# A change to a kernel

A Trainium2 kernel in Tile. Each change is traced through the code before it is run; then its result is given, and at the end why.

## The inputs

From the reference program:

~~~python
D_MODEL = 1024
BATCH = 1
SEQ = 1024
DEPTH = 1
HEAD_DIM = 64
CONV_HEADS = 4
ATTN_HEADS = 8
SGU_HEADS = 4
CONV_W = CONV_HEADS * HEAD_DIM
ATTN_W = ATTN_HEADS * HEAD_DIM
SGU_W = SGU_HEADS * HEAD_DIM
D_MIX = CONV_W + ATTN_W + SGU_W
D_IN_PROJ = 3 * CONV_W + 3 * ATTN_W + 2 * SGU_W
CONV_WIDTH = 3
Q_BLOCK = 128
CHUNK = 128
D_FF = 4 * D_MODEL
PLE_DIM = 256
EPS = 1e-6
kernel_name = "hybrid_conv_stickbreak_sgu_block"
_drawn_inputs = setup_inputs
def setup_inputs(seed: int = 0) -> dict:
    key = jax.random.key(seed)
    ks = jax.random.split(key, 17)
    def nrm(k, shape, scale):
        return jax.random.normal(k, shape, jnp.float32) * scale
    def gain(k, shape):
        return 1.0 + 0.05 * jax.random.normal(k, shape, jnp.float32)
    return {
        "x": nrm(ks[0], (BATCH, SEQ, D_MODEL), 1.0),
        "p": nrm(ks[1], (DEPTH, BATCH, SEQ, PLE_DIM), 1.0),
        "norm1_g": gain(ks[2], (DEPTH, D_MODEL)),
        "w_in": nrm(ks[3], (DEPTH, D_MODEL, D_IN_PROJ), D_MODEL ** -0.5),
        "conv_w": nrm(ks[4], (DEPTH, CONV_WIDTH, CONV_W), CONV_WIDTH ** -0.5),
        "q_norm_g": gain(ks[5], (DEPTH, HEAD_DIM)),
        "k_norm_g": gain(ks[6], (DEPTH, HEAD_DIM)),
        "sgu_norm_g": gain(ks[7], (DEPTH, SGU_W)),
        "sgu_w": nrm(ks[8], (DEPTH, SGU_HEADS, CHUNK, CHUNK), CHUNK ** -0.5),
        "sgu_b": gain(ks[9], (DEPTH, SGU_HEADS, CHUNK)),
        "w_out": nrm(ks[10], (DEPTH, D_MIX, D_MODEL), D_MIX ** -0.5),
        "norm2_g": gain(ks[11], (DEPTH, D_MODEL)),
        "w_ff1": nrm(ks[12], (DEPTH, D_MODEL, D_FF), D_MODEL ** -0.5),
        "w_ff2": nrm(ks[13], (DEPTH, D_FF, D_MODEL), D_FF ** -0.5),
        "norm3_g": gain(ks[14], (DEPTH, D_MODEL)),
        "w_ple_gate": nrm(ks[15], (DEPTH, D_MODEL, D_MODEL), D_MODEL ** -0.5),
        "w_ple_proj": nrm(ks[16], (DEPTH, PLE_DIM, D_MODEL), PLE_DIM ** -0.5),
    }
def setup_inputs(seed=0):
    import zlib
    import numpy as np
    out = dict(_drawn_inputs(seed))
    spreads = {}
    factors = {'q_norm_g': 5.839, 'k_norm_g': 5.822, 'sgu_norm_g': 5.89, 'sgu_b': 4.35, 'norm3_g': 35.417}
    for name, (base, spread) in spreads.items():
        noise = np.random.default_rng([zlib.crc32(name.encode()), seed]).standard_normal(out[name].shape)
        drawn = base * np.exp(spread * noise) if base else spread * noise
        out[name] = __import__('jax').numpy.asarray(drawn.astype(out[name].dtype))
    for name, factor in factors.items():
        out[name] = (out[name] * factor).astype(out[name].dtype)
    return out
~~~

## The kernel

This version passes the check below. Parts that the changes do not touch are left out, as marked.

~~~python
from contextlib import ExitStack
import concourse.bass as bass
import concourse.tile as tile
from concourse import mybir
from concourse._compat import with_exitstack
F32 = mybir.dt.float32
F32R = mybir.dt.float32r
AF = mybir.ActivationFunctionType
ALU = mybir.AluOpType
AX = mybir.AxisListType
P = 128
T = 1024
D = 1024
KT = D // P
HT = 512
HD = 64
PLE = 256
FT = 16
EPS = 1e-6
STAGES = 7
WBUFS = 20
SLOTS = 56
LATE = {"w": 22, "raw": 4, "sum": 6, "tmp": 12, "R": 2}
KC = 8
WARM = 8
UNITS = [(0, 3), (3, 3), (6, 2)]
@with_exitstack
def hybrid_block(ctx: ExitStack, tc: tile.TileContext, a: dict):
    nc = tc.nc
    PSUM = bass.MemoryType.PSUM
    const = ctx.enter_context(tc.tile_pool(name="const", bufs=1))
    small = ctx.enter_context(tc.tile_pool(name="small", bufs=4))
    sp = ctx.enter_context(tc.tile_pool(name="sp", bufs=SLOTS))
    dram = ctx.enter_context(tc.tile_pool(name="dram", bufs=1, space=bass.MemoryType.DRAM))
    front = ExitStack()
    wp = front.enter_context(tc.tile_pool(name="wp", bufs=WBUFS))
    stp = front.enter_context(tc.tile_pool(name="stp", bufs=STAGES))
    tp = front.enter_context(tc.tile_pool(name="tp", bufs=6))
    ps_mm = front.enter_context(tc.tile_pool(name="ps_mm", bufs=2, space=PSUM))
    ps_z = front.enter_context(tc.tile_pool(name="ps_z", bufs=2, space=PSUM))
    ps_tr = front.enter_context(tc.tile_pool(name="ps_tr", bufs=3, space=PSUM))
    ps_av = front.enter_context(tc.tile_pool(name="ps_av", bufs=1, space=PSUM))
    n_of = [0]
    def name(s):
        n_of[0] += 1
        return f"{s}_{n_of[0]}"
    def slot(s, dt=F32, shape=(P, HT)):
        return sp.tile(list(shape), dt, tag="slot", name=name(s))
    def stage(src, cols=HT, queue=nc.sync):
        t = stp.tile([P, HT], F32, tag="stage", name=name("stage"))[:, :cols]
        queue.dma_start(t, src)
        return t
    def pair(s, shape=(P, HT)):
        return slot(s + "_hi", F32R, shape), slot(s + "_lo", F32R, shape)
    def halves(s, dt=F32, shape=(P, HT)):
        return [slot(s, dt, shape) for _ in range(2)]
    def tmp(s, dt=F32, shape=(P, HT)):
        return tp.tile(list(shape), dt, tag="tmp", name=name(s))
    def half_tmp(s, shape=(P, 256)):
        return tp.tile(list(shape), F32, tag="half", name=name(s), bufs=3)
    def bank(pool, s):
        return pool.tile([P, HT], F32, tag=pool.name, name=name(s))
    av_bank = bank(ps_av, "av")
    av_of, turn_of = [0], [0]
    def wide_bank(s):
        turn_of[0] ^= 1
        return bank((ps_mm, ps_z)[turn_of[0]], s)
    half = [slice(0, HT), slice(HT, T)]
    def block(t):
        return t // 4, slice(t % 4 * P, (t % 4 + 1) * P)
    ones = const.tile([P, P], F32, name="ones")
    nc.gpsimd.memset(ones, 1.0)
    warm = bank(ps_tr, "warm")
    for _ in range(WARM):
        nc.tensor.matmul(warm[:, :P], ones, ones, start=True, stop=True)
    ident_r = const.tile([P, P], F32R, name="ident")
    ident = ident_r.bitcast(F32)
    nc.gpsimd.memset(ident, 0.0)
    nc.gpsimd.affine_select(out=ident_r, in_=ident, pattern=[[-1, P]], base=0,
                            channel_multiplier=1, compare_op=ALU.not_equal, fill=1.0)
    below = const.tile([P, P], F32R, name="below")
    nc.gpsimd.memset(below.bitcast(F32), 0.0)
    nc.gpsimd.affine_select(out=below, in_=below.bitcast(F32), pattern=[[-1, P]], base=0,
                            channel_multiplier=1, compare_op=ALU.is_gt, fill=-2.0 ** 60)
    mhalf = const.tile([P, 8], F32, name="mhalf")
    nc.gpsimd.memset(mhalf, -0.5)
    def load_const(key, shape):
        t = const.tile(list(shape), F32, name=f"c_{key}")
        nc.gpsimd.dma_start(t, a[key])
        return t
    g1 = load_const("g1", [P, KT])
    g2 = load_const("g2", [P, KT])
    g3 = load_const("g3", [P, KT])
    minus_g3 = const.tile([P, KT], F32, name="minus_g3")
    nc.vector.tensor_scalar_mul(minus_g3, g3, -1.0)
    gq = load_const("gq", [P, 1])
    gk = load_const("gk", [P, 1])
    last_hi, last_power = [None], [None]
    def split(src, hi, lo, scale=None, low=nc.vector):
        if scale is None:
            last_hi[0] = nc.scalar.copy(hi, src)
            low.tensor_tensor(out=lo, in0=src, in1=hi, op=ALU.subtract)
        else:
            nc.scalar.activation(hi, src, AF.Copy, scale=scale)
            nc.vector.scalar_tensor_tensor(out=lo, in0=src, scalar=scale, in1=hi,
                                           op0=ALU.mult, op1=ALU.subtract)
    def load_w(src, cols, low=nc.vector):
        st = stage(src, cols)
        hi = wp.tile([P, 384], F32R, tag="w", name=name("whi"))
        lo = wp.tile([P, 384], F32R, tag="w", name=name("wlo"))
        split(st, hi[:, :cols], lo[:, :cols], low=low)
        return hi, lo
    def load_units(src):
        out = []
        for u0, n in UNITS:
            hi, lo = load_w(src[:, u0 * P:(u0 + n) * P], n * P)
            out += [(hi[:, i * P:(i + 1) * P], lo[:, i * P:(i + 1) * P]) for i in range(n)]
        return out
    def product(ps, terms, first=True, last=True):
        for i, ((lh, ll), (rh, rl)) in enumerate(terms):
            nc.tensor.matmul(ps, lh, rh, start=first and i == 0, stop=False)
            nc.tensor.matmul(ps, lh, rl, start=False, stop=False)
            done = nc.tensor.matmul(ps, ll, rh, start=False, stop=last and i == len(terms) - 1)
        return done
    def cols(parts, sl):
        return parts[0][:, sl], parts[1][:, sl]
    def power_mhalf(out, in_, n):
        last_power[0] = nc.gpsimd.tensor_tensor(out=out, in0=in_, in1=mhalf[:, :n], op=ALU.pow)
    def square_sum(acc, src, first, eng=nc.gpsimd):
        if first:
            nc.scalar.activation(acc, src, AF.Square)
        else:
            sq = tmp("sq")
            nc.scalar.activation(sq, src, AF.Square)
            eng.tensor_tensor(out=acc, in0=acc, in1=sq, op=ALU.add)
    def mean_square(acc, s):
        ps = bank(ps_tr, "ms_ps")
        for t in range(4):
            nc.tensor.matmul(ps[:, 2 * t:2 * t + 2], acc[:, t * P:(t + 1) * P], ones[:, :2],
                             start=True, stop=True)
        ms = small.tile([P, 4], F32, tag=f"ms{s}", name=name("ms"), bufs=1)
        nc.vector.tensor_scalar(out=ms, in0=ps.rearrange("p (t two) -> p t two", two=2)[:, :4, 0],
                                scalar1=1.0 / D, scalar2=EPS, op0=ALU.mult, op1=ALU.add)
        r = small.tile([P, 4], F32, tag=f"r{s}", name=name("r"), bufs=1)
        power_mhalf(r, ms, 4)
        return ms, r
    def spread(r, R):
        diag = slot("diag", shape=(P, 4, P))
        nc.vector.tensor_tensor(
            out=diag, in0=ident.unsqueeze(1).broadcast_to([P, 4, P]),
            in1=r.unsqueeze(2).broadcast_to([P, 4, P]), op=ALU.mult)
        ps = bank(ps_tr, "R_ps")
        nc.tensor.matmul(ps, ones, diag.rearrange("p t c -> p (t c)"), start=True, stop=True)
        nc.scalar.copy(R, ps)
        return R
    def root_spread(acc, s, R):
        return spread(mean_square(acc, s)[1], R)
    S1 = halves("S1")
    xn = [[None, None] for _ in range(KT)]
    ms1e, r1, r1h = [], [], []
    def normalize(h):
        for k in range(KT):
            xt = stage(a["xT"][k * P:(k + 1) * P, half[h]])
            xn[k][h] = pair("xn")
            split(xt, *xn[k][h], scale=g1[:, k:k + 1])
            square_sum(S1[h], xt, k == 0, nc.vector)
            yield 1
    def root(h):
        ms, r = mean_square(S1[h], f"1{h}")
        r1h.append(r)
        nc.vector.tensor_scalar_mul(ms, ms, EPS)
        for t in range(4):
            ms1e.append(ms[:, t:t + 1])
            r1.append(r[:, t:t + 1])
    attn_scope = ExitStack()
    at = attn_scope.enter_context(tc.tile_pool(name="at", bufs=2))
    lo_p, hi_p = slice(0, HD), slice(HD, P)
    emitted, waiting = [0], []
    def later(units, piece):
        waiting.append((emitted[0] + units, piece))
    def stream(*gens):
        for g in gens:
            for units in g:
                emitted[0] += units
                yield units
                while waiting and waiting[0][0] <= emitted[0]:
                    units = waiting.pop(0)[1]()
                    emitted[0] += units
                    yield units
        while waiting:
            yield waiting.pop(0)[1]()
    def take(gen, units):
        while units > 0:
            got = next(gen, None)
            if got is None:
                return
            units -= got
            yield got
    def weave(first, first_total, second, second_total):
        done = [0, 0]
        while True:
            if done[0] * second_total <= done[1] * first_total:
                got = next(first, None)
                if got is None:
                    return
                done[0] += got
            else:
                done[1] += next(second, 1000)
    w_sums = dram.tile([4, 512, 2048], F32, name="w_sums")
    PIECES = 4
    PASSES = [((0, "A21"), (2, "A11")), ((1, "A11"), (3, "A12")), ((0, "+A22"), (2, "+A21")),
              ((1, "+S1"), (3, "+S2"))]
    LAG = {"A": 0, "+A": 1, "+S1": 2, "+S2": 3}
    def block_sums(i, behind):
        with tc.issue_after(behind[0].ins), tc.issue_after(behind[1].ins):
            for to, what in PASSES[i % 4]:
                piece = i // 4 - LAG[what if what[:2] == "+S" else what[:-2]]
                if not 0 <= piece < PIECES:
                    continue
                of, rows = what[-3:].strip("+"), slice(piece * P, (piece + 1) * P)
                if of[0] == "S":
                    src = w_sums[int(of[1]) - 1]
                else:
                    src = a["w_ff2"][2 * (int(of[1]) - 1) + int(of[2]) - 1]
                    src = src.rearrange("c j p n -> (c j p n)").rearrange("(r n) -> r n", n=2048)
                if what[0] == "+":
                    nc.gpsimd.dma_start(w_sums[to, rows], src[rows], accum_op=ALU.add,
                                        max_dma_last_dim=2048)
                else:
                    nc.scalar.dma_start(w_sums[to, rows], src[rows])
    def w_block(key, of, *at):
        return a[key][(2 * (int(of[1]) - 1) + int(of[2]) - 1, *at)]
    STEPS = [((0, "A21"), (2, "A11")), ((0, "+A22"), (1, "A11")), ((2, "+A21"), (1, "+S1")),
             ((3, "A12"), (3, "+S2"))]
    def block_step(step, sums, blocks, copies):
        for to, what in STEPS[step]:
            of = what.strip("+")
            src = sums(int(of[1]) - 1) if of[0] == "S" else blocks(of)
            if what[0] == "+":
                nc.gpsimd.dma_start(sums(to), src, accum_op=ALU.add, max_dma_last_dim=2048)
            else:
                copies.dma_start(sums(to), src)
    EARLY = 3
    u_sums = dram.tile([EARLY, 4, P, HT], F32, name="u_sums")
    up_step = iter(range(4 * EARLY))
    def up_sums(behind_add, behind_copy):
        i = next(up_step, None)
        if i is not None:
            with tc.issue_after(behind_add.ins), tc.issue_after(behind_copy.ins):
                block_step(i % 4, lambda to: u_sums[i // 4, to],
                           lambda of: w_block("w_ff1", of, i // 4), nc.scalar)
    last_pool, last_act = [None], [None]
    summed = []
    heads = {}
    y_kept = []
    y_dram = dram.tile([6, 2, P, HT], F32, name="y_dram")
    def project(pr):
        wk = [load_w(a["w_qkv"][pr, k], 384, nc.gpsimd if pr and k % 2 == 0 else nc.vector)
              for k in range(KT)]
        QS = [[None, None], [None, None]]
        KH = [[None, None], [None, None]]
        KL = [[None, None], [None, None]]
        V = [None] * 4
        heads[pr] = QS, KH, KL, V
        for t in range(KT):
            th, ts = block(t)
            if t % 4 == 0:
                for hh, other in enumerate((hi_p, lo_p)):
                    KL[hh][th] = slot("KL", F32R)
                    nc.gpsimd.memset(KL[hh][th][other].bitcast(F32), 0.0)
                for hh in range(2):
                    QS[hh][th] = slot("QS", F32R)
                    KH[hh][th] = slot("KH", F32R)
            ps = bank(ps_mm, "qkv_ps")[:, :384]
            for k0 in range(0, KT, 2):
                product(ps, [(cols(xn[k][th], ts), wk[k]) for k in (k0, k0 + 1)],
                        k0 == 0, k0 == KT - 2)
                yield 18
            sq = half_tmp("qk_sq", (P, 4, HD + 1))
            nc.scalar.copy(sq[:, :, HD], ms1e[t].broadcast_to([P, 4]))
            nc.scalar.activation(sq[:, :, :HD], ps[:, :256].rearrange("p (h d) -> p h d", d=HD),
                                 AF.Square, scale=HD ** -0.5)
            ss = small.tile([P, 4], F32, tag="ss", name=name("ss"))
            nc.vector.tensor_reduce(out=ss, in_=sq, axis=AX.X, op=ALU.add)
            rs = small.tile([P, 4], F32, tag="rs", name=name("rs"))
            power_mhalf(rs, ss, 4)
            if t % 2 == 0:
                qk = tp.tile([P, 2, 256], F32, tag="qk", name=name("qk"), bufs=2)
            nc.vector.tensor_tensor(
                out=qk[:, t % 2].rearrange("p (h d) -> p h d", d=HD),
                in0=ps[:, :256].rearrange("p (h d) -> p h d", d=HD),
                in1=rs.unsqueeze(2).broadcast_to([P, 4, HD]), op=ALU.mult)
            if t % 2 == 0:
                V[t // 2] = slot("V", F32R, (P, 2, 2, 2, HD))
            v = V[t // 2][:, t % 2]
            split(ps[:, 256:].rearrange("p (h d) -> p h d", d=HD), v[:, :, 0], v[:, :, 1], scale=r1[t])
            if t % 2 == 1:
                later(72, lambda t=t, qk=qk: turn_qk(heads[pr], t, qk))
    def turn_qk(head, t, qk):
        QS, KH, KL, _ = head
        th = t // 4
        tr = bank(ps_tr, "qk_tr")
        for i in range(2):
            for j in range(2):
                o = j * 256 + i * P
                nc.tensor.transpose(tr[:, o:o + P], qk[:, i, j * P:(j + 1) * P], ident)
        ws = slice((t % 4 - 1) * P, (t % 4 + 1) * P)
        for hh, (own, other) in enumerate(((lo_p, hi_p), (hi_p, lo_p))):
            q, k = tr[own, :256], tr[own, 256:]
            nc.scalar.activation(QS[hh][th][own, ws], q, AF.Copy, scale=gq[own])
            nc.scalar.activation(KH[hh][th][own, ws], k, AF.Copy, scale=gk[own])
            nc.vector.scalar_tensor_tensor(out=QS[hh][th][other, ws], in0=q, scalar=gq[own],
                                           in1=QS[hh][th][own, ws], op0=ALU.mult, op1=ALU.subtract)
            nc.vector.scalar_tensor_tensor(out=KL[hh][th][own, ws], in0=k, scalar=gk[own],
                                           in1=KH[hh][th][own, ws], op0=ALU.mult, op1=ALU.subtract)
            nc.scalar.activation(KH[hh][th][other, ws], k, AF.Copy, scale=gk[own])
        return 8
    PROJECT = KT * 72 + 32
    def attend(pr):
        QS, KH, KL, V = heads[pr]
        yb = y_kept if pr == 3 else None
        if pr == 3:
            y_kept.extend(halves("y_b"))
        weights, both, seen_g = {}, [None], []
        def store_rows():
            while len(summed) > (0 if pr == 3 else 1):
                to, t = summed.pop(0)
                nc.sync.dma_start(to, t[:HD])
        def stick(hh, g):
            weights[hh, g] = []
            for t in (2 * g, 2 * g + 1):
                W = (t + 1) * P
                th, ts = block(t)
                rem = at.tile([P, T], F32, tag="rem", name=name("rem"), bufs=3)
                wt = at.tile([P, T], F32, tag="wt", name=name("wt"), bufs=4)
                for kh in reversed(range(th + 1)):
                    n = min(HT, W - kh * HT)
                    ks = slice(kh * HT, kh * HT + n)
                    z = bank(ps_z, "z")[:, :n]
                    nc.tensor.matmul(z, QS[hh][th][:, ts], KH[hh][kh][:, :n],
                                     start=True, stop=False)
                    nc.tensor.matmul(z, QS[hh][th][:, ts], KL[hh][kh][:, :n],
                                     start=False, stop=kh < th)
                    if kh == th:
                        nc.tensor.matmul(z[:, n - P:], ident_r, below, start=False, stop=True)
                    nc.scalar.activation(rem[:, ks], z, AF.Sigmoid, scale=-HD ** -0.5)
                    last_act[0] = nc.scalar.activation(wt[:, ks], z, AF.Sigmoid,
                                                       scale=HD ** -0.5)
                back = rem[:, :W][:, ::-1]
                nc.vector.tensor_tensor_scan(out=back, data0=back, data1=back, initial=1.0,
                                             op0=ALU.mult, op1=ALU.bypass)
                on_vector = t in (3, 5, 7)
                done = (nc.vector if on_vector else nc.gpsimd).tensor_tensor(
                    out=wt[:, :W - 1], in0=wt[:, :W - 1], in1=rem[:, 1:W], op=ALU.mult)
                if not on_vector:
                    last_pool[0] = done
                weights[hh, g].append(wt)
                yield 2 * (t + 1) + 10
        def gather(hh, g):
            own = slice(hh * HD, (hh + 1) * HD)
            wts = weights.pop((hh, g))
            av_of[0] ^= 1
            av = av_bank[:, av_of[0] * 256:(av_of[0] + 1) * 256]
            def turn(j):
                tr = bank(ps_tr, "w_tr")
                n = 0
                parts = []
                for kb in (2 * j, 2 * j + 1):
                    first = 0 if kb <= 2 * g else 1
                    parts.append((kb, n, first))
                    for i in range(first, 2):
                        nc.tensor.transpose(tr[:, n:n + P], wts[i][:, kb * P:(kb + 1) * P], ident)
                        n += P
                hi, lo = tmp("wT_hi", F32R), tmp("wT_lo", F32R)
                split(tr[:, :n], hi[:, :n], lo[:, :n])
                return parts, hi, lo, n // P
            turned = []
            for j in range(-2, g + 1):
                if j + 2 <= g:
                    turned.append(turn(j + 2))
                    yield 2 * turned[-1][3] + 10
                if j < 0:
                    continue
                parts, hi, lo, _ = turned.pop(0)
                for kb, o, first in parts:
                    m = 256 - first * P
                    lhs = V[kb // 2][:, kb % 2, hh].rearrange("p two d -> p (two d)")
                    for part in (hi, lo):
                        nc.tensor.matmul(av[:, first * P:], lhs, part[:, o:o + m],
                                         start=kb == 0 and part is hi,
                                         stop=kb == 2 * g + 1 and part is lo)
                yield 8
            if yb is None:
                if both[0] is None:
                    both[0] = slot("y_both")
                t = both[0]
                nc.scalar.copy(t[:, (g % 2) * 256:(g % 2 + 1) * 256], av)
                if len(seen_g) % 2:
                    nc.gpsimd.dma_start(t[:HD], t[HD:], accum_op=ALU.add)
                    summed.append((y_dram[pr, g // 2, own], t))
                    both[0] = None
                seen_g.append(g)
                return
            low = half_tmp("av_lo")
            nc.scalar.copy(low[:HD], av[HD:])
            nc.vector.tensor_tensor(out=yb[g // 2][own, (g % 2) * 256:(g % 2 + 1) * 256],
                                    in0=av[:HD], in1=low[:HD], op=ALU.add)
        return stick, gather, store_rows
    def attention():
        steps = [(pr, hh, g) for pr in range(4)
                 for hh, gs in ((0, range(4)), (1, reversed(range(4)))) for g in gs]
        parts = {0: attend(0)}
        yield from parts[0][0](*steps[0][1:])
        for i, (pr, *step) in enumerate(steps):
            if i + 1 < len(steps):
                nxt, *ahead = steps[i + 1]
                if nxt not in parts:
                    parts[nxt] = attend(nxt)
                yield from parts[nxt][0](*ahead)
            block_sums(i, (last_pool[0], last_act[0]))
            if pr == 3:
                up_sums(last_pool[0], last_act[0])
            yield from parts[pr][1](*step)
            if i % 2 == 1:
                parts[pr][2]()
            if i % 8 == 7:
                yield None
    AHEAD = 26
    ATTEND = 2 * (72 + 8 * 10 + 72 + 10 * 10 + 80)
    gs_b = const.tile([P, 256], F32, name="gs_b")
    nc.gpsimd.dma_start(gs_b, a["sgu_g"].partition_broadcast(P))
    sgb = load_const("sgu_b", [P, 4])
    cw = load_const("conv_w", [P, 2, 3])
    def gating():
        wsT = slot("wsT", shape=(P, 4, P))
        nc.sync.dma_start(wsT, a["sgu_wT"])
        nc.gpsimd.affine_select(out=wsT, in_=wsT, pattern=[[0, 4], [1, P]], base=0,
                                channel_multiplier=-1, compare_op=ALU.is_ge, fill=0.0)
        ws = pair("ws", (P, 4, P))
        split(wsT, *ws)
        wk = vu_parts
        def mix(th, vp, vu):
            turned = [slot("y_c") for _ in range(2)]
            for j in range(2):
                ps = bank(ps_tr, "sv").rearrange("p (g n) -> p g n", g=2)
                yc = tmp("yc", shape=(P, 4, 2, HD))
                for i in range(2):
                    g = 2 * j + i
                    product(ps[:, i], [((ws[0][:, g], ws[1][:, g]), (vp[0][:, g], vp[1][:, g]))])
                    for c in range(2):
                        nc.vector.scalar_tensor_tensor(
                            out=yc[:, 2 * c:2 * c + 2, i],
                            in0=ps[:, i, c * P:(c + 1) * P].rearrange("p (t e) -> p t e", e=HD),
                            scalar=sgb[:, g:g + 1], in1=vu[c][:, :, 256 + g * HD:256 + (g + 1) * HD],
                            op0=ALU.add, op1=ALU.mult)
                later(30 + 20 * j, lambda j=j, yc=yc: turn_c(th, j, yc, turned[j]))
            return 24
        def turn_c(th, j, yc, y):
            tr = bank(ps_tr, "c_tr")
            for t in range(4):
                nc.tensor.transpose(tr[:, t * P:(t + 1) * P],
                                    yc[:, t].rearrange("p g e -> p (g e)"), ident)
            nc.scalar.copy(y, tr)
            nc.sync.dma_start(y_dram[4 + j, th], y)
            return 8
        for t in range(KT):
            th, ts = block(t)
            ps = wide_bank("vu_ps")
            for k in range(KT):
                product(ps, [(cols(xn[k][th], ts), wk[k])], k == 0, k == KT - 1)
                yield 12
            if t % 4 == 0:
                root(th)
                yield 1
            if t % 4 == 0:
                vp = [at.tile([P, 4, 4 * HD], F32R, tag="rem", name=name("vn"), bufs=3)
                      for _ in range(2)]
                vus = []
            if t % 2 == 0:
                vus.append(at.tile([P, 2, HT], F32, tag="wt", name=name("vu"), bufs=4))
            vu = vus[-1][:, t % 2]
            nc.scalar.activation(vu, ps, AF.Gelu, scale=r1[t])
            v = vu[:, :256]
            v4 = v.rearrange("p (g e) -> p g e", e=HD)
            sq = half_tmp("v_sq")
            nc.scalar.activation(sq, v, AF.Square)
            ss = small.tile([P, 4], F32, tag="vss", name=name("vss"))
            nc.vector.tensor_reduce(out=ss, in_=sq.rearrange("p (g e) -> p g e", e=HD),
                                    axis=AX.X, op=ALU.add)
            nc.vector.tensor_scalar(out=ss, in0=ss, scalar1=1.0 / HD, scalar2=EPS,
                                    op0=ALU.mult, op1=ALU.add)
            rs = small.tile([P, 4], F32, tag="vrs", name=name("vrs"))
            power_mhalf(rs, ss, 4)
            nc.vector.tensor_tensor(out=v4, in0=v4, in1=rs.unsqueeze(2).broadcast_to([P, 4, HD]),
                                    op=ALU.mult)
            nc.vector.tensor_tensor(out=v, in0=v, in1=gs_b, op=ALU.mult)
            here = slice(t % 4 * HD, (t % 4 + 1) * HD)
            split(v4, vp[0][:, :, here], vp[1][:, :, here])
            if t % 4 == 3:
                later(250, lambda th=th, vp=vp, vu=vus: mix(th, vp, vu))
    GATING = 2 * (4 * KT * 12 + 1 + 24 + 16)
    y_a = []
    def convolve():
        R1 = [spread(r, slot("R1")) for r in r1h]
        yield 32
        for i in range(2):
# ... lines 507 to 509 left out
            for which in ("c", "h", "b"):
                wu = load_units(a["w_conv"]["chb".index(which) * 2 + i])
                for h in range(2):
# ... lines 513 to 518 left out
                    elif which == "h":
                        nc.vector.tensor_tensor(out=u[h], in0=ps, in1=u[h], op=ALU.mult)
                        nc.gpsimd.tensor_tensor(out=u[h], in0=u[h], in1=R1[h], op=ALU.mult)
                        nc.scalar.activation(acc[h], u[h], AF.Copy, scale=cw[:, i, 2:3])
                        for back in (1, 2):
                            w = cw[:, i, 2 - back:3 - back]
                            spans = [(u[h][:, :HT - back], acc[h][:, back:])]
                            if h:
                                spans.append((u[0][:, HT - back:], acc[1][:, :back]))
                            for src, dst in spans:
                                nc.vector.scalar_tensor_tensor(out=dst, in0=src, scalar=w, in1=dst,
                                                               op0=ALU.mult, op1=ALU.add)
                        nc.gpsimd.tensor_tensor(out=acc[h], in0=acc[h], in1=R1[h], op=ALU.mult)
                    else:
                        nc.vector.tensor_tensor(out=acc[h], in0=ps, in1=acc[h], op=ALU.mult)
    CONVOLVE = 6 * 2 * KT * 12
    pp_dram = dram.tile([KT, P, T], F32, name="pp_dram")
    p_parts = [[None, None], [None, None]]
    wple = []
    for h in range(2):
        for k in range(2):
# ... lines 540 to 542 left out
            p_parts[k][h] = pair("p")
            split(st, *p_parts[k][h])
    for c0, n in UNITS[1:]:
        for k in range(2):
# ... lines 547 to 549 left out
    for n in range(KT):
        next(first_half)
        st = stage(a["w_vu"][n])
        vu_parts.append(pair("vu"))
        split(st, *vu_parts[n])
        pp = at.tile([P, T], F32, tag="wt", name=name("pp"), bufs=4)
        for h in range(2):
# ... lines 557 to 559 left out
            (nc.vector.tensor_copy if h else nc.scalar.copy)(pp[:, half[h]], ps)
        nc.gpsimd.dma_start(pp_dram[n], pp)
    for _ in normalize(1):
        pass
    alone = stream(gating(), project(0))
    fill = stream(project(1), project(2), project(3), convolve())
    for _ in take(alone, GATING + PROJECT - 100):
        pass
    attending = attention()
    for _ in take(attending, AHEAD):
        pass
    for _ in alone:
        pass
    for pr in range(4):
        while waiting:
            emitted[0] += waiting.pop(0)[1]()
        weave(attending, ATTEND - (AHEAD if pr == 3 else 0), fill,
              PROJECT if pr < 3 else CONVOLVE * 0.72)
    y = [[], []]
    ORDER = (0, 1, 2, 4, 5, 6, 3, 7)
    def kept(i, h):
        return y_kept[h] if i == 3 else y_a[i - 6][h] if i > 5 else None
    def bring(h):
        i = ORDER[len(y[h])]
        src = kept(i, h)
        src = stage(y_dram[i, h]) if src is None else src
        y[h].append(pair("y"))
        split(src, *y[h][-1])
        last_act[0] = last_hi[0]
    def early_units(src):
        out = []
        for i in range(2):
            st = stage(src[:, i * HT:(i + 1) * HT])
            parts = pair("wo")
            split(st, *parts)
            out += [cols(parts, slice(k * P, (k + 1) * P)) for k in range(4)]
        return out
# ... lines 597 to 601 left out
        for _ in take(fill, CONVOLVE * 0.28 / 7):
            pass
        up_sums(last_pool[0], last_act[0])
    for _ in fill:
# ... lines 606 to 610 left out
    late = ctx.enter_context(tc.tile_pool(name="late", bufs=1, reuse_waits="tile"))
    ps = ctx.enter_context(tc.tile_pool(name="ps", bufs=8, space=PSUM, reuse_waits="tile"))
    def late_slot(tag, s, dt=F32):
        return late.tile([P, HT], dt, tag=tag, name=name(s), bufs=LATE[tag])
    def late_bank(s):
        return ps.tile([P, HT], F32, tag="ps", name=name(s))
    def fetch(src, tag="raw"):
        t = late_slot(tag, "raw")
        nc.sync.dma_start(t, src)
        return t
    def two_parts(src, make):
        hi, lo = make("hi"), make("lo")
        split(src, hi, lo)
        return hi, lo
    def w_pair(src):
        return two_parts(fetch(src), lambda s: late_slot("w", f"w_{s}", F32R))
    def unit(parts, k):
        return cols(parts, slice(k * P, (k + 1) * P))
    def plain_units(src):
        parts = [w_pair(src[:, i * HT:(i + 1) * HT]) for i in range(2)]
        return [unit(parts[k // 4], k % 4) for k in range(KT)]
    OPERAND = {1: "A11", 2: "A12", 4: "A22", 5: "S1", 6: "S2", 7: "S3", 3: "S4"}
    def down_operand(p, c, j):
        of = OPERAND[p]
        if of[0] == "A":
            return w_block("w_ff2", of, c, j)
        s = w_sums[int(of[1]) - 1].rearrange("r n -> (r n)")
        return s.rearrange("(c j p n) -> c j p n", j=4, p=P, n=2 * HT)[c, j]
    def subtract(eng, out, x, y):
        return eng.tensor_tensor(out=out, in0=x, in1=y, op=ALU.subtract)
    def add(eng, out, x, y):
        return eng.tensor_tensor(out=out, in0=x, in1=y, op=ALU.add)
    def token_sums(b11, b12, b21, b22, eng, t1, t2, t3, t4):
        subtract(eng, t1, b11, b12)
        add(eng, t2, b22, t1)
        subtract(eng, t3, b22, b12)
        subtract(eng, t4, t2, b21)
    def run(bank, w, b, first, last, part=slice(None)):
        w, b = w[part], b[part]
        for k, ((lh, ll), (rh, rl)) in enumerate(zip(w, b, strict=True)):
            for i, (l, r) in enumerate(((lh, rh), (lh, rl), (ll, rh))):
                done = nc.tensor.matmul(bank, l, r, start=first and k == 0 and i == 0,
                                        stop=k == len(b) - 1 and i == 2, skip_group_check=True)
        return done
    UP = (1, 6, 5, 7, 2, 3, 4)
    FIRST = (1, 2, 6, 5, 7, 3, 4)
    raw_of, up_pairs = {}, {}
    def load_up(q, to, of):
        tag = "sum" if to[0] == "S" else "raw"
        src = u_sums[q, int(of[1]) - 1] if of[0] == "S" else w_block("w_ff1", of, q)
        raw_of[q, to] = fetch(src, tag)
    def add_up(q, to, of):
        src = raw_of[q, of] if of[0] == "S" else w_block("w_ff1", of, q)
        nc.gpsimd.dma_start(raw_of[q, to], src, accum_op=ALU.add)
    def pair_up(q, p):
        parts = two_parts(raw_of[q, OPERAND[p]], lambda s: late_slot("w", f"w_{s}", F32R))
        up_pairs[q, p] = [unit(parts, k) for k in range(4)]
    events = []
    for q in range(FT):
# ... lines 670 to 677 left out
        events += [(base + at, what, q, *args) for at, what, *args in sums + (
            (-2.1, load_up, "A11", "A11"),
            (3.8 if q == 0 else 2, load_up, "A12", "A12"), (4, load_up, "A22", "A22"))]
        for k, p in enumerate(UP if q else FIRST):
            events.append((base + k + 0.5 if q else (-3.5, -0.99, -0.98, -0.97, -0.96, -0.4, -0.3)[k],
                       pair_up, q, p))
# ... lines 684 to 686 left out
    def supply(until):
        while events and events[0][0] < until:
            _, what, *args = events.pop(0)
            what(*args)
    S2 = [late_slot("R", "S2") for _ in range(2)]
    h_dram = dram.tile([KT, 2, P, HT], F32, name="h_dram")
# ... lines 693 to 695 left out
    def late_squares(acc, src, first, by_dma=False, apart=False):
        if first:
            nc.scalar.activation(acc, src, AF.Square)
            return
        sq = late_slot("tmp", "sq")
        nc.scalar.activation(sq, src, AF.Square)
        if apart:
            return sq
        if by_dma:
            return nc.gpsimd.dma_start(acc, sq, accum_op=ALU.add)
        return add(nc.gpsimd, acc, acc, sq)
    def root_of(parts, s):
        ps_ms = late_bank("ms_ps")
        for t in range(4):
            for i, part in enumerate(parts):
                nc.tensor.matmul(ps_ms[:, 2 * t:2 * t + 2], part[:, t * P:(t + 1) * P],
                                 ones[:, :2], start=i == 0, stop=i == len(parts) - 1)
        ms = small.tile([P, 4], F32, tag=f"ms{s}", name=name("ms"), bufs=1)
        nc.vector.tensor_scalar(out=ms, in0=ps_ms.rearrange("p (t two) -> p t two", two=2)[:, :4, 0],
                                scalar1=1.0 / D, scalar2=EPS, op0=ALU.mult, op1=ALU.add)
        r = small.tile([P, 4], F32, tag=f"r{s}", name=name("r"), bufs=1)
# ... lines 717 to 722 left out
    def spread_root(diag, R):
        bank_r = late_bank("R_ps")
        nc.tensor.matmul(bank_r, ones, diag.rearrange("p t c -> p (t c)"), start=True, stop=True)
        nc.scalar.copy(R, bank_r)
    def hn_pair(src):
        return two_parts(src, lambda s: slot(f"hn_{s}", F32R))
    last_sqs = []
    tiles = [(h, n) for h in range(2) for n in (0, 4, 1, 5, 2, 6, 3, 7)]
    to_bring, x_of = iter(tiles), {}
    def bring_x():
        h, n = next(to_bring, (1, 3))
        if h == 1 and n in (3, 7):
            return
        x_of[h, n] = slot("xt")
        nc.scalar.dma_start(x_of[h, n], a["xT"][n * P:(n + 1) * P, half[h]])
    for _ in range(3):
        bring_x()
    late_bank("pass"), late_bank("pass")
    for h in range(2):
        for n in (0, 4, 1, 5, 2, 6, 3, 7):
# ... lines 743 to 757 left out
            o_ps = late_bank("o_ps")
            block_end = product(o_ps, [(wu[i], y_parts[h][k]) for k, i in enumerate(ORDER)])
            if h == 0:
                i = ORDER[len(y_parts[1])]
                src = kept(i, 1)
                src = fetch(y_dram[i, 1], "sum") if src is None else src
                y_parts[1].append(two_parts(src, lambda s: late_slot("w", f"y_{s}", F32R)))
            if h == 1 and n == 7:
# ... lines 766 to 768 left out
            t = hg[n][h] = late_slot("tmp", "hg")
            nc.scalar.activation(t, xt, AF.Copy, scale=g2[:, n:n + 1])
            summed = late_squares(S2[h], xt, n == 0, h == 1, end)
            if end:
# ... lines 773 to 784 left out
    f_dram = dram.tile([FT, 7, P, HT], F32, name="f_dram")
    def squared(t, src, h, bound):
        nc.vector.scalar_tensor_tensor(out=t, in0=src, scalar=0.0, in1=R2[h], op0=bound, op1=ALU.mult)
        nc.scalar.activation(t, t, AF.Square)
# ... lines 789 to 793 left out
    for i in range(FT):
        slots = iter(range(7 * i, 7 * i + 7))
        def product_up(bank, p, first, last):
            slot_no = next(slots)
            done = run(bank, up_pairs.pop((i, p)), hn[p], first, last)
            supplied(slot_no)
            return done
        def supplied(slot_no):
            supply(slot_no + 1)
            if stores:
                to, t = stores.pop(0)
                nc.sync.dma_start(to, t)
# ... lines 806 to 854 left out
        t3 = f12
        token_sums(f11, f12, f21, f22, nc.gpsimd, t1, t2, t3, t4)
        stores += [(f_dram[i, p - 1], t) for p, t in
                   ((3, f22), (1, f11), (2, f21), (5, t1), (6, t2), (7, t3), (4, t4))]
    for to, t in stores:
        nc.sync.dma_start(to, t)
    g_sums = dram.tile([4, 4, P, HT], F32, name="g_sums")
    pace = const.tile([P, 2], F32, name="pace")
    def gate_sums(i, behind):
        if not 0 <= i < 16:
            return
        paced = nc.gpsimd.tensor_copy(pace, behind[:, :2])
        with tc.issue_after(paced.ins):
            block_step(i % 4, lambda to: g_sums[to, i // 4],
                       lambda of: w_block("w_ple_gate", of, i // 4), nc.gpsimd)
    h_res = [[None, None] for _ in range(KT)]
    u_sum = [None] * 4
    S3 = [late_slot("R", "S3") for _ in range(2)]
    R3 = S3
    DOWN = [(1, 5, 2, 3, 6, 7, 4), (1, 2, 6, 7, 4, 5, 3)]
    CHUNKS = FT // KC
    steps = [(c, p, j) for c in range(CHUNKS) for p in DOWN[c] for j in range(4)]
    def f_pairs():
        for c in range(CHUNKS):
            for p in DOWN[c]:
                for k in range(KC):
                    t = fetch(f_dram[c * KC + k, p - 1], "sum")
                    yield (c, p), two_parts(t, lambda s: slot(f"f_{s}", F32R))
    f_of, f_made = {}, f_pairs()
    def make_f(n):
        for _ in range(n):
            made = next(f_made, None)
            if made:
                f_of.setdefault(made[0], []).append(made[1])
    def down_parts():
        for c, p, j in steps:
            src = down_operand(p, c, j)
            parts = [w_pair(src[:, i * HT:(i + 1) * HT]) for i in range(KC // 4)]
            yield [unit(parts[k // 4], k % 4) for k in range(KC)]
    w_of, w_made = [], down_parts()
# ... lines 895 to 897 left out
    MATE = {2: 1, 3: 5, 4: 7}
    def residual(n, h):
        if h_res[n][h] is None:
            h_res[n][h] = slot("h")
            nc.sync.dma_start(h_res[n][h], h_dram[n, h])
        return h_res[n][h]
    def finish(n, h):
        apart = n == (3 if h else KT - 1)
        sq = late_squares(S3[h], h_res[n][h], not seen[h], apart=apart)
        if apart:
            last_sq[h] = sq
        seen[h] = True
    h3 = {p: [None] * 4 for p in range(1, 8)}
    scaled = {}
    def scale_h(of, n, h, g):
        t = scaled[of, n % 4] = slot("hg")
        nc.scalar.activation(t, h_res[n][h], AF.Copy, scale=g[:, n:n + 1])
    def h3_pair(p, n, h):
        h3[p][n % 4] = pair("h3")
        split(h_res[n][h], *h3[p][n % 4], scale=g3[:, n:n + 1])
    def sum_h(to, of, j):
        nc.gpsimd.dma_start(scaled[to, j], scaled[of, j], accum_op=ALU.add)
    def h3_sum(p, of, j):
        h3[p][j] = two_parts(scaled[of, j], lambda s: slot(f"h3_{s}", F32R))
    seen, last_sq = [False, False], [None, None]
    for s, (c, p, j) in enumerate(steps):
        bank = d_bank.pop((MATE[p], j)) if p in MATE else late_bank("d_ps")
        if p in (1, 5, 7):
# ... lines 926 to 930 left out
        if p == 1:
            if c == 0:
                u_sum[j] = slot("u")
                nc.scalar.copy(u_sum[j], bank)
            else:
# ... lines 936 to 975 left out
    def gate_parts():
        for p in GATE:
            for j in range(4):
                of = OPERAND[p]
                src = w_block("w_ple_gate", of, j) if of[0] == "A" else g_sums[int(of[1]) - 1, j]
                parts = w_pair(src)
                yield [unit(parts, k) for k in range(4)]
    def gated(n, h, src, t, c, sign=1.0, by_dma=False):
        nc.vector.tensor_tensor(out=t, in0=src, in1=R3[h][:, c], op=ALU.mult)
        nc.scalar.activation(t, t, AF.Sigmoid, scale=sign)
        nc.vector.tensor_tensor(out=t, in0=t, in1=pps[n, h][:, c], op=ALU.mult)
        if by_dma:
            nc.gpsimd.dma_start(t, h_res[n][h][:, c], accum_op=ALU.add)
        else:
            add(nc.vector, t, t, h_res[n][h][:, c])
        queue = nc.sync if by_dma or (n, h) in ((KT - 1, 0), (KT - 2, 0)) else nc.gpsimd
        queue.dma_start(a["out"][n * P:(n + 1) * P, half[h]][:, c], t)
    def bring_pp(n, h):
        pps[n, h] = fetch(pp_dram[n][:, half[h]], "sum")
    GATE = (1, 2, 3, 6, 5, 7, 4)
    MATE = {2: 1, 4: 7}
    pps, v_of, e_of = {}, {}, {}
    whole, pieces = (slice(0, HT),), (slice(0, 256), slice(256, HT))
    w_made = gate_parts()
    w_of = [next(w_made)]
# ... lines 1001 to 1058 left out
def kernel(**inputs):
# ... lines 1060 to 1065 left out
    def per_k(w):
        return w.reshape(-1, P, w.shape[1])
    def blocks(w):
        n = w.shape[1] // P
        return w.reshape(KT, P, n, P).transpose(2, 1, 0, 3).reshape(n, P, KT * P)
    def quad_blocks(w, j, k):
        r = w.reshape(2, -1, k, P, 2, j, P).transpose(4, 0, 1, 5, 3, 2, 6)
        return r.reshape(4, -1, j, P, k * P)
    def column(g):
        return g.reshape(-1, P).T
    qkv = [np.concatenate([w_in[:, o + pr * P:o + (pr + 1) * P] for o in (q0, k0, v0)], axis=1)
           for pr in range(4)]
    arrays = {
        "xT": i["x"][0].T,
# ... lines 1080 to 1083 left out
        "gq": np.concatenate([i["q_norm_g"][0]] * 2)[:, None],
        "gk": np.concatenate([i["k_norm_g"][0]] * 2)[:, None],
        "w_qkv": np.stack([per_k(w) for w in qkv]),
        "w_vu": per_k(np.concatenate([w_in[:, s0:], w_in[:, u0:s0]], axis=1)),
# ... lines 1088 to 1101 left out
    a = {k: nc.dram_tensor(f"in_{k}", v.shape, F32, kind="ExternalInput").ap()
         for k, v in arrays.items()}
    a["out"] = nc.dram_tensor("out_T", (D, T), F32, kind="ExternalOutput").ap()
# ... lines 1105 to 1109 left out
~~~

## The check

Each version is built for the chip and then run in the instruction-level simulator with its race detector on. The run must end, and the outputs must be finite and agree with the reference within bounds. A version can fail by a data race, a semaphore race, a deadlock, NaN or inf, wrong values, a read of memory that it has not written, or a refusal by the build. The simulator fills memory that was never written with NaN and refuses most reads of bytes that still belong to an earlier tile. Tile gives a tile its slot at its first write; tiles of one tag take their slots in the order in which the code first writes them, while other ready work may be reordered; a deadlock over slots is found when the kernel is built.

## Change 1, to the kernel above

~~~diff
--- before.py
+++ after.py
@@ -19,7 +19,7 @@
 EPS = 1e-6
 STAGES = 7
 WBUFS = 20
-SLOTS = 56
+SLOTS = 50
 LATE = {"w": 22, "raw": 4, "sum": 6, "tmp": 12, "R": 2}
 KC = 8
 WARM = 8
@@ -254,6 +254,10 @@
     heads = {}
     y_kept = []
     y_dram = dram.tile([6, 2, P, HT], F32, name="y_dram")
+    k_lo = [[const.tile([P, HT], F32R, name=f"k_lo{hh}{i}") for i in range(3)] for hh in range(2)]
+    for hh, other in enumerate((hi_p, lo_p)):
+        for t in k_lo[hh]:
+            nc.gpsimd.memset(t[other].bitcast(F32), 0.0)
     def project(pr):
         wk = [load_w(a["w_qkv"][pr, k], 384, nc.gpsimd if pr and k % 2 == 0 else nc.vector)
               for k in range(KT)]
@@ -265,10 +269,8 @@
         for t in range(KT):
             th, ts = block(t)
             if t % 4 == 0:
-                for hh, other in enumerate((hi_p, lo_p)):
-                    KL[hh][th] = slot("KL", F32R)
-                    nc.gpsimd.memset(KL[hh][th][other].bitcast(F32), 0.0)
                 for hh in range(2):
+                    KL[hh][th] = k_lo[hh][(2 * pr + th) % 3]
                     QS[hh][th] = slot("QS", F32R)
                     KH[hh][th] = slot("KH", F32R)
             ps = bank(ps_mm, "qkv_ps")[:, :384]
@@ -276,6 +278,10 @@
                 product(ps, [(cols(xn[k][th], ts), wk[k]) for k in (k0, k0 + 1)],
                         k0 == 0, k0 == KT - 2)
                 yield 18
+            if t % 2 == 0:
+                V[t // 2] = slot("V", F32R, (P, 2, 2, 2, HD))
+            v = V[t // 2][:, t % 2]
+            split(ps[:, 256:].rearrange("p (h d) -> p h d", d=HD), v[:, :, 0], v[:, :, 1], scale=r1[t])
             sq = half_tmp("qk_sq", (P, 4, HD + 1))
             nc.scalar.copy(sq[:, :, HD], ms1e[t].broadcast_to([P, 4]))
             nc.scalar.activation(sq[:, :, :HD], ps[:, :256].rearrange("p (h d) -> p h d", d=HD),
@@ -290,10 +296,6 @@
                 out=qk[:, t % 2].rearrange("p (h d) -> p h d", d=HD),
                 in0=ps[:, :256].rearrange("p (h d) -> p h d", d=HD),
                 in1=rs.unsqueeze(2).broadcast_to([P, 4, HD]), op=ALU.mult)
-            if t % 2 == 0:
-                V[t // 2] = slot("V", F32R, (P, 2, 2, 2, HD))
-            v = V[t // 2][:, t % 2]
-            split(ps[:, 256:].rearrange("p (h d) -> p h d", d=HD), v[:, :, 0], v[:, :, 1], scale=r1[t])
             if t % 2 == 1:
                 later(72, lambda t=t, qk=qk: turn_qk(heads[pr], t, qk))
     def turn_qk(head, t, qk):
@@ -308,12 +310,12 @@
         for hh, (own, other) in enumerate(((lo_p, hi_p), (hi_p, lo_p))):
             q, k = tr[own, :256], tr[own, 256:]
             nc.scalar.activation(QS[hh][th][own, ws], q, AF.Copy, scale=gq[own])
-            nc.scalar.activation(KH[hh][th][own, ws], k, AF.Copy, scale=gk[own])
+            for part in (own, other):
+                nc.scalar.activation(KH[hh][th][part, ws], k, AF.Copy, scale=gk[own])
             nc.vector.scalar_tensor_tensor(out=QS[hh][th][other, ws], in0=q, scalar=gq[own],
                                            in1=QS[hh][th][own, ws], op0=ALU.mult, op1=ALU.subtract)
             nc.vector.scalar_tensor_tensor(out=KL[hh][th][own, ws], in0=k, scalar=gk[own],
                                            in1=KH[hh][th][own, ws], op0=ALU.mult, op1=ALU.subtract)
-            nc.scalar.activation(KH[hh][th][other, ws], k, AF.Copy, scale=gk[own])
         return 8
     PROJECT = KT * 72 + 32
     def attend(pr):
~~~

### Trace

1. Diff by hunk.
 - `SLOTS` 56 to 50: pool `sp`, tag "slot", 2 KiB per partition per slot.
 - `k_lo`: 2 x 3 tiles in `const`, [128, 512] F32R, with the `other` half zeroed once on gpsimd.
 - `project`, `t % 4 == 0`: `KL[hh][th] = k_lo[hh][(2 * pr + th) % 3]` replaces a fresh slot and its memset.
 - `project`: V slot and V split move ahead of `qk_sq`. They read `ps[:, 256:]` and `r1[t]`.
 - `turn_qk`: both KH writes now precede the QS and KL vector ops.

2. Space. Six tiles of 2048 bytes add 12288 bytes to `const`. Six fewer slots remove 12288 bytes. Both pools live for the whole kernel, so the total is unchanged.

3. Zeros in `k_lo`. For hh=0 `other` is `hi_p`, and `turn_qk` writes `KL[0][th][own, ws]` with own = `lo_p`. For hh=1 the halves swap. Nothing writes the `other` half after the memset, so one memset per tile suffices, and it stands before every `project`. The own half is written 256 columns at a time (t=1: 0:256, t=3: 256:512). `stick` reads `KL[hh][kh][:, :n]`, and the columns it names belong to turns emitted earlier. No unwritten bytes are read.

4. V move. `r1[t]` comes from `root`, called in `gating`, which precedes `project(0)` in `alone`. No other "slot" tile is first written between V's old and new place, and both stand before the `later` call that queues `turn_qk`, so tag order is unchanged. Closed.

5. `turn_qk` order. The KL op reads `KH[hh][th][own, ws]`, written by the first trip of `for part in (own, other)`. The second trip writes the other half. Operands and values match those before. Closed.

6. Slots at 50, around gating. Is there a cycle? xn takes 8 x 2 x 2 = 32, `vu_parts` 16, S1 2: exactly 50. `wsT` then waits for S1[0], which `root(0)` releases without taking a slot. `ws` hi waits for S1[1], which `root(1)` at t=4 releases. `ws` lo waits for a vu slot, released by the t=7 products. Do those depend on `mix(0)`, which needs `ws`? Their banks are emptied by Gelu into "wt" tiles: two per half, bufs=4, with no need of mix. Only `vp` of the second half (tag "rem", bufs=3) waits for mix. The chain ends, provided ready work passes waiting work. Tight, but no cycle found. Lines 540 to 549, partly left out, precede this and are not guessed at.

7. Slots in attention. At the second half of the next pair: xn 32, old pair 12 minus QS and KH of hh=0 (4), QS[1][1], KH[1][1], V[3] and V[2] (4), giving 36. The new pair adds 12, and one or two `y_both` tiles bring it to about 50. Waiting is possible, but the remaining QS and KH releases come from sticks, which take no slot, and those of V from gathers, which take one only for `y_both`. In pair 3, `y_kept` and convolve compete in the same way; hh=0 releases four after `stick(0,3)`. No certain cycle.

8. Rotation of `k_lo`. Pair p has th=0 at 2p mod 3 and th=1 at 2p+1. Pair p+1 has th=0 at 2p+2 and th=1 at 2p+3 = 2p mod 3: the tile of pair p, th=0. These are not fresh tiles, so Tile orders conflicting accesses by code order and keeps no second copy. Question: does every `stick` of pair p that reads `KL[hh][0]` come in code order before `turn_qk(t=5)` of pair p+1?

9. Attention order for pair 0. hh=1 runs g = 3, 2, 1, 0. `stick` is emitted one step ahead. Gather costs by g are 24, 50, 76, 102. The first stick, 26 units, is taken by AHEAD. Before `stick(1,0)` the weave has counted sticks 152-26 + 152-26 = 252, gathers of hh=0 252, and gathers (1,3) and (1,2) 102 + 76. That is 682. `stick(1,0)` then yields 12 (t=0) and 14 (t=1).

10. Fill order in weave 0, `project(1)`. Each t yields 4 x 18. The turn for t=1 is due at 216 and adds 8; the turn for t=3 is due at 368 and adds 8. For t=5, `later(72, ...)` is called at 6 x 72 + 16 = 448, so it is due at 520. Fill reaches 520 at the end of t=6, and its next call runs `turn_qk(5)`.

11. Interleaving. The rule is `done[0] * second_total <= done[1] * first_total` with 608 and 808. At done = (682, 502): 502 x 808 / 608 = 667, so fill advances to 520. At 520 the threshold is 691, and 682 is below it, so `stick(1,0)` t=0 is emitted, giving 694. Since 694 > 691, fill runs `turn_qk(5)`, giving 528. It writes `KL[1][1][own, ws]` of pair 1 = `k_lo[1][3 % 3]` = `k_lo[1][0]`, with ws = 0:256. The threshold is now 701.7, so `stick(1,0)` t=1 is emitted and reads `KL[1][0][:, :256]` of pair 0, the same tile. It gets pair 1's low parts.

12. Later trips. Weave 0 ends when fill reaches 618, that is, 18 into `project(2)`. In weave 1 the t=5 turn therefore follows done[1] = 502, threshold 667. It is emitted at done[0] = 674, before 682, so both t=0 and t=1 of `stick(1,0)` read `k_lo[1][2]` after the overwrite. In weave 2 fill is further ahead (36): done[1] = 484, threshold 643, with the same result, while `stick(1,1)` (570 to 606) is just safe. For hh=0 the last read is `stick(0,3)`, far earlier. th=0 of pair p+1 reuses pair p-1's th=1, whose reads ended in the previous weave.

13. Consequence. Tile orders the write and the later read, so there is no race, and the bytes are finite and written. The matmul adds q times another pair's residual instead of its own. The correct low part is lost and a foreign one of similar size is added. The Trainium skill does not give F32R's precision, so the size is uncertain. The residual is small relative to k, but `q_norm_g` and `k_norm_g` are scaled by about 5.8, making logits large, and `norm3_g` is scaled by about 35. The error spans heads 1, 3 and 5 over the first 256 tokens (for head 1, only tokens 128 to 255). The kernel carries three-term products throughout, which suggests bounds tight enough to notice.

14. Weighing. The stale-operand read follows from code order on every schedule. Slot pressure at exactly 50 is only a possible deadlock. Forecast: wrong values, with doubt resting on the size of the residual against the bound.

Verdict before the run: it gives wrong values (chance of passing: 25 in 100).

### Result

The version deadlocked.

~~~text
DeadlockException: Deadlock detected!
Tile raw_1417_6210 (needed by I-6211, InstDMACopy from kernel.py::621) is waiting for a slot of tag 'sum' of pool 'late' (bufs=6); all of that tag's slots are held by raw_1367_5999, raw_1368_6001, raw_1379_6031, raw_1390_6115, raw_1402_6151, raw_1406_6171.
Tile hn_hi_1359_5982 (needed by I-5984, InstTensorCopy from kernel.py::101) is waiting for a slot of tag 'slot' of pool 'sp' (bufs=50); all of that tag's slots are held by hn_hi_1126_5112, hn_hi_1135_5156, hn_hi_1150_5212, hn_hi_1165_5268, hn_hi_1180_5324, hn_hi_1194_5378, hn_hi_1208_5432, hn_hi_1222_5486, hn_hi_1244_5585, hn_hi_1246_5589, hn_hi_1248_5593, hn_hi_1250_5597, hn_hi_1252_5601, hn_hi_1279_5713, hn_hi_1281_5717, hn_hi_1283_5721, hn_hi_1285_5725, hn_hi_1287_5729, hn_hi_1311_5833, hn_hi_1313_5837, hn_hi_1315_5841, hn_hi_1317_5845, hn_hi_1319_5849, hn_hi_1355_5974, hn_hi_1357_5978, hn_ [cut]
Tile raw_1431_6294 (needed by I-6295, InstDMACopy from kernel.py::621) is waiting for a slot of tag 'raw' of pool 'late' (bufs=4); all of that tag's slots are held by raw_1391_6117, raw_1396_6127, raw_1399_6133, raw_1425_6251.
If the tiles on a line above must be live at the same time, raise bufs= for their tag or give some of them another tag.
  line 1107, in kernel: with tile.TileContext(nc, schedule_with_timeline_sim=True) as tc:
~~~

## Trying a fix

The cut 'slot' line shows `hn_hi_1359_5982` without one of 50 slots, the visible holders all hn tiles. `run` zips four weight units with `hn[p]` strictly, so seven products take 7 x 4 pairs x 2 = 56 tiles, each reused over `range(FT)`. `SLOTS = 50` set this off; the 'sum' and 'raw' waits likely follow. Steps 2 and 7 took six slots away for good, though only attention needs `k_lo`. A repair must supply 56 late slots without added space: `k_lo` as `sp` tiles is freed after the last `stick`, whereas keeping it in `const` adds 12288 bytes. The overwrite of step 11 also stands, hidden by the build: th=1 must reuse th=1, last read by `stick(1,2)` at 470, before `turn_qk(5)` beyond 643; th=0 alternates over two tiles.

~~~diff
--- before.py
+++ after.py
@@ -20,5 +20,5 @@
 STAGES = 7
 WBUFS = 20
-SLOTS = 50
+SLOTS = 56
 LATE = {"w": 22, "raw": 4, "sum": 6, "tmp": 12, "R": 2}
 KC = 8
@@ -255,5 +255,5 @@
     y_kept = []
     y_dram = dram.tile([6, 2, P, HT], F32, name="y_dram")
-    k_lo = [[const.tile([P, HT], F32R, name=f"k_lo{hh}{i}") for i in range(3)] for hh in range(2)]
+    k_lo = [[slot("k_lo", F32R) for _ in range(3)] for _ in range(2)]
     for hh, other in enumerate((hi_p, lo_p)):
         for t in k_lo[hh]:
@@ -271,5 +271,5 @@
             if t % 4 == 0:
                 for hh in range(2):
-                    KL[hh][th] = k_lo[hh][(2 * pr + th) % 3]
+                    KL[hh][th] = k_lo[hh][2 if th else pr % 2]
                     QS[hh][th] = slot("QS", F32R)
                     KH[hh][th] = slot("KH", F32R)
~~~

Before attention ends, six persistent tiles leave at least 50 slots, as in the version whose build got past that part. Afterwards all 56 serve hn, and the space total equals that of the passing kernel. With the new index no tile is rewritten before the earlier pair's last `stick` in code order: th=1 has over 170 units of room. The remaining risk is a changed schedule with slots tight around gating, or a left-out user of slots. Passing is likely. Chance of passing: 87 in 100.

The patched version passed the check.

The run confirms that 56 recycled slots let the build finish and that the patched version passes the check; it was not run on a chip. The lines that fill `hn` (773 to 784) are left out, so the count of 56 is read from `run`'s strict zip and the seven products, and the cut message does not name all 50 holders. The patch cures the fault. It gives up overlap: a th=1 `turn_qk` now waits for the preceding pair's th=1 sticks, and six slots stay held into pair 2's attention, four of them into pair 3's. Zeroing each tile once is kept. The index hunk was not tested alone, so no run shows that the old rotation fails the check. The printed code shows no other place to mend.

## Why change 1 failed

The rule that decides the case is Tile's: a slot returns to its tag only after the last access to its tile, and a tile in a pool with its own permanent space returns nothing to that tag. Before the change, each pair's `KL` tiles were ordinary slots, so they came back to the tag after the last `stick` and all 56 slots could serve `hn`.

The second fault has its own rule: Tile orders conflicting accesses to one tile (the same bytes, at least one a write) by code order and keeps no second copy. Fresh `KL` slots for each pair had kept a late `stick` from reading the next pair's low parts.

On a chip. The build stops while the instructions are being ordered, so no program exists and nothing reaches a chip.

The trace in hindsight. Step 2 went wrong by omission: "the total is unchanged" compares bytes, while the six slots moved from a pool that recycles to `const`, which does not. Steps 6 and 7 counted slots only up to attention and convolve, and step 14 then called slot pressure "only a possible deadlock". No step visited `hn_pair`, the seven-entry `UP` or the `FT` loop, where the count could be had before any run.

Steps 8 to 12 hold on the overwrite in the emission order: a recount of the pacing gives the same order. Two figures are off without changing it. In step 11 fill reaches 520 at done[0] = 674, so the state (682, 502) does not occur; in step 12 `stick(1,1)` spans 572 to 606, not 570 to 606. Step 13's bounds "tight enough to notice" were assumed. The deadlock came before any values, and the patched version removes the overwrite, so neither run shows whether the foreign residual would exceed the bounds.

To carry over. When a change lowers a shared tag's slot count, whether or not it moves tiles into a permanent pool, count the live tiles of that tag in every phase that uses it, not only the phase edited. Equal bytes do not replace slots that later tiles would have reused.
